# Splitting the first token tile's value-projection accumulation around the transposes and operand splitting of the opening pipeline

A Trainium2 kernel in Tile, reviewed for correctness before it was run.

## The reference

~~~python
import jax, jax.numpy as jnp
from jax import lax
import numpy as np
D_MODEL = 1024
BATCH = 1
SEQ = 1024
DEPTH = 1
DEC_BATCH = 1
DEC_SEQ = 512
PAST_LEN = 128
A_HEADS = 8
A_HEAD_DIM = 128
A_WIDTH = A_HEADS * A_HEAD_DIM
B_WIDTH = D_MODEL
CONV_WIDTH = 3
CHUNK = 64
EPS = 1e-6
F_MIN = 1e-20
SPLIT_WIDTHS = (A_WIDTH, A_WIDTH, A_WIDTH, A_WIDTH, A_WIDTH, B_WIDTH, B_WIDTH, B_WIDTH, B_WIDTH, D_MODEL, D_MODEL)
PROJ_WIDTH = sum(SPLIT_WIDTHS)
SPLIT_POINTS = tuple(sum(SPLIT_WIDTHS[:j + 1]) for j in range(len(SPLIT_WIDTHS) - 1))
kernel_name = "hgrn2_shortconv_gated_hybrid_encoder"
def _rmsnorm(x, g):
    xf = x.astype(jnp.float32)
    y = xf * lax.rsqrt(jnp.mean(xf * xf, axis=-1, keepdims=True) + EPS)
    return (y * g.astype(jnp.float32)).astype(x.dtype)
def _lower_bounds(raw):
    p = jax.nn.softmax(raw.astype(jnp.float32), axis=0)
    return jnp.cumsum(p, axis=0) - p[0:1]
def _forget(f_raw, lb):
    f_raw = f_raw.astype(jnp.float32)
    f = lb + (1.0 - lb) * jax.nn.sigmoid(f_raw)
    logf = jnp.log(jnp.maximum(f, F_MIN))
    one_minus_f = (1.0 - lb) * jax.nn.sigmoid(-f_raw)
    return logf, one_minus_f
def _to_heads(a):
    b, L, _ = a.shape
    return a.reshape(b, L, A_HEADS, A_HEAD_DIM).transpose(0, 2, 1, 3).astype(jnp.float32)
def _gla_chunk_scan(q, k, v, logf):
    b, h, L, dk = q.shape
    dv = v.shape[-1]
    n = L // CHUNK
    def to_chunks(a):
        return jnp.moveaxis(a.reshape(b, h, n, CHUNK, a.shape[-1]), 2, 0)
    qc, kc, vc, gc = to_chunks(q), to_chunks(k), to_chunks(v), to_chunks(logf)
    mask = jnp.tril(jnp.ones((CHUNK, CHUNK), dtype=bool))[:, :, None]
    def step(S, inp):
        q_, k_, v_, g_ = inp
        G = jnp.cumsum(g_, axis=2)
        diff = G[:, :, :, None, :] - G[:, :, None, :, :]
        decay = jnp.where(mask, jnp.exp(jnp.minimum(diff, 0.0)), 0.0)
        scores = jnp.einsum('bhtsk,bhsk->bhts', q_[:, :, :, None, :] * decay, k_)
        o = (jnp.einsum('bhts,bhsv->bhtv', scores, v_)
             + jnp.einsum('bhtk,bhkv->bhtv', q_ * jnp.exp(G), S))
        G_last = G[:, :, -1:, :]
        k_dec = k_ * jnp.exp(G_last - G)
        S = S * jnp.exp(G_last[:, :, 0, :])[..., None] + jnp.einsum('bhsk,bhsv->bhkv', k_dec, v_)
        return S, o
    S0 = jnp.zeros((b, h, dk, dv), jnp.float32)
    _, o = lax.scan(step, S0, (qc, kc, vc, gc))
    return jnp.moveaxis(o, 0, 2).reshape(b, h, L, dv)
def _hgrn2_bidir(q, i, f_fw, f_bw, lb_fw, lb_bw, hnorm_g):
    b, L, _ = q.shape
    qh = _to_heads(q) * (A_HEAD_DIM ** -0.5)
    vh = _to_heads(i)
    def one_direction(f_raw, lb, reverse):
        logf, one_minus_f = _forget(f_raw, lb)
        logf = _to_heads(logf)
        kh = _to_heads(one_minus_f)
        if reverse:
            flip = lambda a: jnp.flip(a, axis=2)
            return flip(_gla_chunk_scan(flip(qh), flip(kh), flip(vh), flip(logf)))
        return _gla_chunk_scan(qh, kh, vh, logf)
    o = one_direction(f_fw, lb_fw, False) + one_direction(f_bw, lb_bw, True)
    o = o * lax.rsqrt(jnp.mean(o * o, axis=-1, keepdims=True) + EPS)
    o = o * hnorm_g.astype(jnp.float32).reshape(A_HEADS, 1, A_HEAD_DIM)
    return o.transpose(0, 2, 1, 3).reshape(b, L, A_WIDTH)
def _centred_short_conv(u, w, bias):
    up = jnp.pad(u, ((0, 0), (1, 1), (0, 0)))
    return up[:, :-2] * w[0] + up[:, 1:-1] * w[1] + up[:, 2:] * w[2] + bias
def _layer(x, norm_g, w_in, lb_fw, lb_bw, hnorm_g, conv_w, conv_b, w_a, w_b, w_o):
    h = _rmsnorm(x, norm_g)
    proj = jnp.einsum('bld,de->ble', h, w_in)
    (q, f_fw, f_bw, i, z_a, c_B, c_C, c_x, z_b, g_a, g_b) = jnp.split(proj, SPLIT_POINTS, axis=-1)
    o_a = _hgrn2_bidir(q, i, f_fw, f_bw, lb_fw, lb_bw, hnorm_g).astype(x.dtype)
    p_a = jnp.einsum('ble,ed->bld', o_a * jax.nn.silu(z_a), w_a)
    conv = _centred_short_conv(c_C * c_x, conv_w, conv_b)
    p_b = jnp.einsum('ble,ed->bld', c_B * conv * jax.nn.silu(z_b), w_b)
    merged = jax.nn.sigmoid(g_a) * p_a + jax.nn.sigmoid(g_b) * p_b
    return x + jnp.einsum('bld,de->ble', merged, w_o)
def _trunk(x, norm_g, w_in, lb_fw_all, lb_bw_all, hnorm_g, conv_w, conv_b, w_a, w_b, w_o, final_g):
    for l in range(DEPTH):
        x = _layer(x, norm_g[l], w_in[l], lb_fw_all[l], lb_bw_all[l], hnorm_g[l],
                   conv_w[l], conv_b[l], w_a[l], w_b[l], w_o[l])
    return _rmsnorm(x, final_g)
def setup_inputs(seed: int = 0) -> dict:
    key = jax.random.key(seed)
    ks = jax.random.split(key, 14)
    f32 = jnp.float32
    nrm = jax.random.normal
    return {
        "x_prompt": nrm(ks[0], (BATCH, SEQ, D_MODEL), f32),
        "x_sample": nrm(ks[1], (DEC_BATCH, DEC_SEQ, D_MODEL), f32),
        "norm_g": 1.0 + 0.05 * nrm(ks[2], (DEPTH, D_MODEL), f32),
        "w_in": nrm(ks[3], (DEPTH, D_MODEL, PROJ_WIDTH), f32) * (D_MODEL ** -0.5),
        "lb_fwd": 1.0 + 0.1 * nrm(ks[4], (DEPTH, A_WIDTH), f32),
        "lb_bwd": 1.0 + 0.1 * nrm(ks[5], (DEPTH, A_WIDTH), f32),
        "hnorm_g": 1.0 + 0.05 * nrm(ks[6], (DEPTH, A_WIDTH), f32),
        "conv_w": nrm(ks[7], (DEPTH, CONV_WIDTH, B_WIDTH), f32) * (CONV_WIDTH ** -0.5),
        "conv_b": 0.02 * nrm(ks[8], (DEPTH, B_WIDTH), f32),
        "w_a": nrm(ks[9], (DEPTH, A_WIDTH, D_MODEL), f32) * (A_WIDTH ** -0.5),
        "w_b": nrm(ks[10], (DEPTH, B_WIDTH, D_MODEL), f32) * (B_WIDTH ** -0.5),
        "w_o": nrm(ks[11], (DEPTH, D_MODEL, D_MODEL), f32) * (D_MODEL ** -0.5),
        "final_g": 1.0 + 0.05 * nrm(ks[12], (D_MODEL,), f32),
    }
def reference(x_prompt, x_sample, norm_g, w_in, lb_fwd, lb_bwd, hnorm_g, conv_w, conv_b, w_a, w_b, w_o, final_g):
    lb_fw_all = _lower_bounds(lb_fwd)
    lb_bw_all = _lower_bounds(lb_bwd)
    y_prompt = _trunk(x_prompt, norm_g, w_in, lb_fw_all, lb_bw_all, hnorm_g, conv_w, conv_b, w_a, w_b, w_o, final_g)
    y_sample = _trunk(x_sample, norm_g, w_in, lb_fw_all, lb_bw_all, hnorm_g, conv_w, conv_b, w_a, w_b, w_o, final_g)
    return (y_prompt, y_sample)
_drawn_inputs = setup_inputs
def setup_inputs(seed=0):
    import zlib
    import numpy as np
    out = dict(_drawn_inputs(seed))
    spreads = {}
    factors = {'hnorm_g': 3.718, 'conv_b': 8.0}
    for name, (base, spread) in spreads.items():
        noise = np.random.default_rng([zlib.crc32(name.encode()), seed]).standard_normal(out[name].shape)
        drawn = base * np.exp(spread * noise) if base else spread * noise
        out[name] = __import__('jax').numpy.asarray(drawn.astype(out[name].dtype))
    for name, factor in factors.items():
        out[name] = (out[name] * factor).astype(out[name].dtype)
    return out
~~~

## The kernel before

This version read memory that it had not written, or went out of bounds:

~~~text
RuntimeError: Attempt to read data for sbuf tensor s2_h_92 (id: 12) accessed memory that's uninitialized
~~~

Parts that the change does not touch are left out, as marked.

~~~python
from contextlib import ExitStack
from functools import partial
import numpy as np
import concourse.bass as bass
import concourse.tile as tile
from concourse import mybir
from concourse._compat import with_exitstack
F32 = mybir.dt.float32
F32R = mybir.dt.float32r
U8 = mybir.dt.uint8
AF = mybir.ActivationFunctionType
ALU = mybir.AluOpType
PSUM = bass.MemoryType.PSUM
DRAM = bass.MemoryType.DRAM
P = 128
D = 1024
NH = 8
KT = 8
TB = 512
CPB = TB // P
Q32 = 32
EPS = 1e-6
F_MIN = 1e-20
SMALL = (1, 2, 4, 8, 16)
LEVELS = SMALL + (32, 64)
SPLIT = {n: i * NH for i, n in enumerate(("q", "ff", "fb", "i", "za", "cB", "cC", "cx", "zb", "ga", "gb"))}
WARM = 8
PASSES = ((0, 0), (0, 1), (1, 0))
def ap(t, start, dims):
    full = t[:]
    return bass.AP(full.tensor, full.offset + start, [list(full.ap[0]), *[list(d) for d in dims]])
@with_exitstack
def trunk_kernel(ctx: ExitStack, tc: tile.TileContext, xs, w, outs, masks_d, ident_d):
    nc = tc.nc
    V, A, G, T = nc.vector, nc.scalar, nc.gpsimd, nc.tensor
    load = store = nc.sync.dma_start
    const = ctx.enter_context(tc.tile_pool(name="const", bufs=1))
    dram = ctx.enter_context(tc.tile_pool(name="dram", bufs=1, space=DRAM))
    x_p, x_s = xs
    x_tiles = [x_p[i * P:(i + 1) * P, :] for i in range(8)] + [x_s[i * P:(i + 1) * P, :] for i in range(4)]
    o_tiles = [outs[0][i * P:(i + 1) * P, :] for i in range(8)] + [outs[1][i * P:(i + 1) * P, :] for i in range(4)]
    ident = const.tile([P, P], F32, name="ident")
    neghalf = const.tile([P, CPB], F32, name="neghalf")
    V.memset(neghalf, -0.5)
    def split(hi, lo, src):
        A.activation(hi, src, AF.Copy)
        V.tensor_tensor(lo, src, hi.bitcast(F32), op=ALU.subtract)
    def mm_tokens(out, lhs, parts):
        for k in range(KT):
            for n, (a, b) in enumerate(PASSES):
                T.matmul(out, lhs(k, a), parts[k // 2][b][:, k % 2, :],
                         start=k == 0 and n == 0, stop=k == KT - 1 and n == 2)
    def mm_channels(out, whl, rhs):
        for k in range(KT):
            for n, (a, b) in enumerate(PASSES):
                T.matmul(out, whl[a][:, k, :], rhs(k, b), start=k == 0 and n == 0, stop=k == KT - 1 and n == 2)
    def rsqrt(pool, t, name):
        r = pool.tile(list(t.shape), F32, name=f"rs_{name}")
        G.tensor_tensor(r, t, neghalf[:, :t.shape[-1]], op=ALU.pow)
        return r
    keep = ctx.enter_context(tc.tile_pool(name="keep", bufs=1, reuse_waits="tile"))
    def slot(pool, i):
        return [pool.tile([P, 4, TB], F32R, name=f"s{i}_{x}") for x in "hl"]
    hs_d = dram.tile([P, KT, TB], F32, name="hs_d")
    v_d = dram.tile([12, P, D], F32, name="v_d")
    zg_d = dram.tile([NH, P, 2 * TB], F32, name="zg_d")
    ws_d = dram.tile([len(SPLIT) * NH, 2, P, KT, P], F32, name="ws_d")
    wv_d = dram.tile([2, P, KT, D], F32, name="wv_d")
    fkq_d = [dram.tile([NH, P, 5, TB], F32, name=f"fkq_d{t}") for t in range(2)]
    def by_block(name):
        p, q = dram.tile([KT, P, 2 * TB], F32, name=f"{name}_p"), dram.tile([KT, P, TB], F32, name=f"{name}_s")
        return [p, q], [p[:, :, 0:TB], p[:, :, TB:2 * TB], q]
    (cz_x, cz_d), (oz_x, oz_d), (pb_x, _), (m_x, _), (ga_x, ga_d), (gb_x, gb_d) = (
        by_block(n) for n in ("cz", "oz", "pb", "m", "sga", "sgb"))
    sg_d = {"ga": ga_d, "gb": gb_d}
    def gate_value(out, z, h):
        A.activation(out, z, AF.Sigmoid)
        V.scalar_tensor_tensor(out, z, hgc[:, h:h + 1], out, op0=ALU.mult, op1=ALU.mult)
    def forget(f, k, raw, d, h):
        A.activation(f, raw, AF.Sigmoid)
        A.activation(k, raw, AF.Sigmoid, scale=-1.0)
        V.tensor_scalar(f, f, omls[d][:, h:h + 1], lbs[d][:, h:h + 1], op0=ALU.mult, op1=ALU.add)
        V.tensor_scalar_max(f, f, F_MIN)
        V.tensor_scalar_mul(k, k, omls[d][:, h:h + 1])
    def conv(out, u, j):
        n = out.shape[-1]
        V.tensor_scalar(out, u[:, 1:1 + n], cw[:, 1, j:j + 1], cb[:, j:j + 1], op0=ALU.mult, op1=ALU.add)
        V.scalar_tensor_tensor(out, u[:, 0:n], cw[:, 0, j:j + 1], out, op0=ALU.mult, op1=ALU.add)
        V.scalar_tensor_tensor(out, u[:, 2:2 + n], cw[:, 2, j:j + 1], out, op0=ALU.mult, op1=ALU.add)
    outer, right, left, order_pe = (ExitStack() for _ in range(4))
    with ExitStack() as st:
        pool = lambda name, **k: st.enter_context(tc.tile_pool(name=name, **k))
        hp = pool("htp", bufs=1, reuse_waits="tile")
        B = {n: slot(keep if i < 2 else hp, i) for i, n in enumerate(("B11", "T2", "T3", "T1", "B21", "T4", "B22"))}
        vst, p0st = ExitStack(), ExitStack()
        wv, pv = (vst.enter_context(tc.tile_pool(name=n, bufs=1)) for n in ("wv", "pv"))
        psv = vst.enter_context(tc.tile_pool(name="psv", bufs=1, space=PSUM))
        p0 = p0st.enter_context(tc.tile_pool(name="p0", bufs=2, side="right"))
        B["B12"] = [pv.tile([P, 4, TB], F32R, name=f"B12_{s}") for s in "hl"]
        xt, rn = {}, {}
        def x_load(i):
            xt[i] = p0.tile([P, D], F32, name="x_sb", bufs=5)
            load(xt[i], x_tiles[i])
        def square(i):
            ss = p0.tile([P, 1], F32, name="ss", bufs=4)
            A.activation(p0.tile([P, D], F32, name="junk", bufs=1), xt[i], AF.Square, scale=D ** -0.5, accum_out=ss)
            V.tensor_scalar_add(ss, ss, EPS)
            rn[i] = p0.tile([P, 1], F32, name="rs_x", bufs=4)
            G.tensor_tensor(rn[i], ss, neghalf[:, 0:1], op=ALU.pow)
        def scaled(i, half):
            y = xt[i][:, half * TB:(half + 1) * TB]
            V.scalar_tensor_tensor(y, y, rn[i], gain[:, half * TB:(half + 1) * TB], op0=ALU.mult, op1=ALU.mult)
        def transposed(i, half):
            tp = psv.tile([P, 4, P], F32, name="tp", bufs=4)
            for k in range(4):
                T.transpose(tp[:, k, :], xt[i][:, (4 * half + k) * P:(4 * half + k + 1) * P], ident)
            return tp
        def tile_parts(i, half, tp):
            cols = slice(i % CPB * P, (i % CPB + 1) * P)
            if i < 8:
                split(*(z[:, :, cols] for z in B[f"B{half + 1}{i // CPB + 1}"]), tp)
            else:
                t = p0.tile([P, 4, P], F32, name="hs")
                A.copy(t, tp)
                store(hs_d[:, 4 * half:4 * half + 4, cols], t)
        def mixed(k):
            t = wp.tile([P, 4, TB], F32, name="w2_raw", bufs=2)
            q = {n: t[:, i, :] for i, n in enumerate(("B11", "B12", "B21", "B22"))}
            for n in q:
                V.tensor_tensor(q[n], B[n][0][:, k, :].bitcast(F32), B[n][1][:, k, :].bitcast(F32), op=ALU.add)
            for n, x, y in (("B11", "B12", "B11"), ("B12", "B22", "B12"), ("B22", "B22", "B11"), ("B21", "B21", "B22")):
                V.tensor_tensor(q[n], q[x], q[y], op=ALU.subtract)
            for n, x in (("T2", "B22"), ("T3", "B12"), ("T1", "B11"), ("T4", "B21")):
                split(*(z[:, k, :] for z in B[n]), q[x])
        parts = [[[z[:, k % 4, :] for z in B["T1" if k < 4 else "T3"]] for k in range(KT)],
                 [[wv.tile([P, TB], F32R, name=f"v_{s}", bufs=KT) for s in "hl"] for k in range(KT)]]
        raws = {}
        def value_load(half, k):
            raws[half, k] = p0.tile([P, TB], F32, name="v_raw", bufs=8)
            c0 = SPLIT["i"] * P + half * TB
            load(raws[half, k], w["w_in"][k * P:(k + 1) * P, c0:c0 + TB])
        def value_parts(half, k):
            split(*parts[half][k], raws[half, k])
        def value_products(i, half, pp, ks):
            for k in ks:
                for m, (a, b) in enumerate(PASSES):
                    T.matmul(pp, B[f"B{k // 4 + 1}{i // CPB + 1}"][a][:, k % 4, i % CPB * P:(i % CPB + 1) * P],
                             parts[half][k][b], start=k == 0 and m == 0, stop=k == KT - 1 and m == 2)
        def bank_v():
            return psv.tile([P, TB], F32, name="pp", bufs=4)
        def values_out(i, half, pp):
            s = pv.tile([P, TB], F32, name="st", bufs=2)
            A.copy(s, pp)
            store(v_d[i, :, half * TB:(half + 1) * TB], s)
        tiles = [[0], [1], [2], [3], [4], [5, 8], [6, 9], [7, 10], [11]]
        flat = sum(tiles, [])
        def next_loads(n):
            for i in flat[len(xt):len(xt) + n]:
                x_load(i)
        order = ExitStack()
        order.enter_context(tc.manual_schedule(engines={T.engine, A.engine, V.engine}))
        next_loads(1)
        gain_row = [pv.tile([P, TB], F32, name="st", bufs=2)[0:1, :] for _ in range(2)]
        for c, g in enumerate(gain_row):
            nc.scalar.dma_start(g, w["norm_g"][:, c * TB:(c + 1) * TB])
        nc.scalar.dma_start(ident, ident_d)
        value_load(0, 0)
        value_load(0, 1)
        next_loads(1)
        for k in range(2, KT):
            value_load(0, k)
        next_loads(3)
        idle = p0.tile([P, P], F32, name="idle", bufs=1)
        V.memset(idle, 1.0)
        gain = p0.tile([P, D], F32, name="gain", bufs=1)
        def warm(n):
            for _ in range(n):
                T.matmul(psv.tile([P, 4, P], F32, name="tp", bufs=4)[:, 0, :], idle, idle, start=True, stop=True)
        def spread(c):
            g = psv.tile([P, TB], F32, name="pp", bufs=4)
            T.matmul(g, idle[0:1, :], gain_row[c], start=True, stop=True)
            return g
        warm(WARM)
        g = [spread(0), spread(1)]
        V.tensor_copy(gain[:, 0:TB], g[0])
        square(0)
        scaled(0, 0)
        t0 = transposed(0, 0)
        V.tensor_copy(gain[:, TB:], g[1])
        scaled(0, 1)
        t1 = transposed(0, 1)
        value_parts(0, 0)
        tile_parts(0, 0, t0)
        value_parts(0, 1)
        tile_parts(0, 1, t1)
        value_parts(0, 2)
        square(1)
        value_parts(0, 3)
        scaled(1, 0)
        value_parts(0, 4)
        scaled(1, 1)
        def step(i, cut):
            now, then = (tiles[i + n] if i + n < len(tiles) else [] for n in (1, 2))
            pp = bank_v()
            if i:
                for n in then:
                    square(n)
            value_products(i, 0, pp, range(cut))
            tps = [(n, half, transposed(n, half)) for n in now for half in range(2)]
            if i == 0:
                for k in range(5, KT):
                    value_parts(0, k)
            for x in tps:
                tile_parts(*x)
            next_loads(sum(map(len, tiles[:i + 2])) + 5 - len(xt))
            if i == 0:
                for n in then:
                    square(n)
            for n in then:
                scaled(n, 0)
                scaled(n, 1)
            if i > 1:
                for k in range(i - 2, KT if i == 7 else i - 1):
                    value_load(1, k)
                    value_parts(1, k)
            value_products(i, 0, pp, range(cut, KT))
            values_out(i, 0, pp)
        step(0, 6)
        for i in range(1, 8):
            step(i, 4)
        order.close()
        order.enter_context(tc.manual_schedule(engines={T.engine}))
        lbs, omls = [], []
        for name, src in (("lbb", "lb_bwd"), ("lbf", "lb_fwd")):
            raw = const.tile([P, NH], F32, name=f"raw_{name}")
            load(raw, w[src].rearrange("o (h p) -> p (o h)", p=P))
            e = const.tile([P, NH], F32, name=f"e_{name}")
            V.tensor_tensor(e, raw, raw, op=ALU.subtract)
            A.activation(e, e, AF.Exp)
            r = const.tile([P, NH], F32, name=f"r_{name}")
            V.reciprocal(r, e)
            V.tensor_tensor(r, e, r, op=ALU.mult)
            lb = const.tile([P, NH], F32, name=name)
            V.tensor_tensor(lb, r, r, op=ALU.subtract)
            oml = const.tile([P, NH], F32, name=f"om_{name}")
            V.tensor_scalar(oml, lb, -1.0, 1.0, op0=ALU.mult, op1=ALU.add)
            lbs.append(lb)
            omls.append(oml)
        hgc = const.tile([P, NH], F32, name="hgc")
        load(hgc, w["hnorm_g"].rearrange("o (h p) -> p (o h)", p=P))
        cw = const.tile([P, 3, NH], F32, name="cw")
        load(cw, w["conv_w"].rearrange("o t (j p) -> p (o t) j", p=P))
        cb = const.tile([P, NH], F32, name="cb")
        load(cb, w["conv_b"].rearrange("o (j p) -> p (o j)", p=P))
        mk_f = const.tile([P, len(SMALL) * Q32], F32, name="mk_f")
        load(mk_f, masks_d)
        mk = const.tile([P, len(SMALL), Q32], U8, name="mk")
        V.tensor_copy(mk, mk_f.rearrange("p (l c) -> p l c", c=Q32))
        p0st.close()
        rp = outer.enter_context(tc.tile_pool(name="rp", bufs=1, side="right", reuse_waits="tile"))
        cs = right.enter_context(tc.tile_pool(name="cs", bufs=1, side="right", reuse_waits="tile"))
        wp = st.enter_context(tc.tile_pool(name="wpp", bufs=1, side="right", reuse_waits="tile"))
        for n, i in enumerate((4, 5, 6, 7, 0, 1, 2, 3)):
            pp = bank_v()
            value_products(i, 1, pp, range(KT))
            values_out(i, 1, pp)
            if n in (0, 1, 3, 4):
                mixed((0, 1, None, 2, 3)[n])
        order.close()
        vst.close()
        cp, ps = pool("cp", bufs=1, reuse_waits="tile"), pool("psp", bufs=1, space=PSUM, reuse_waits="tile")
        def w2_parts(src):
            hl = [wp.tile([P, 4, P], F32R, name=f"w2_{s}", bufs=5) for s in "hl"]
            split(*hl, src)
            return hl
        def project2(n1, n2, j):
            raw = wp.tile([P, 4, TB], F32, name="w2_raw", bufs=2).rearrange("p (m a) (k c) -> p m (a k) c", m=2, c=P)
            for m, n in enumerate((n1, n2)):
                col = (SPLIT[n] + j) * P
                load(raw[:, m, :, :], w["w_in"][:, col:col + P].rearrange("(k p) c -> p k c", p=P))
            a11, a12, a21, a22 = (raw[:, m, 4 * k:4 * k + 4, :] for m in range(2) for k in range(2))
            S = cp.tile([P, 4, 4, P], F32, name="w2_S", bufs=1)
            s1, s2, s3, s4 = (S[:, i, :, :] for i in range(4))
            V.tensor_tensor(s1, a21, a22, op=ALU.add)
            V.tensor_tensor(s2, s1, a11, op=ALU.subtract)
            V.tensor_tensor(s3, a11, a21, op=ALU.subtract)
            V.tensor_tensor(s4, a12, s2, op=ALU.subtract)
            def parts(src, kept=None):
                hl = w2_parts(src)
                if kept:
                    for a, z in enumerate(hl):
                        store(ws_d[SPLIT[(n1, n2)[kept[0]]] + j, a, :, 4 * kept[1]:4 * kept[1] + 4, :], z.bitcast(F32))
                return hl
            def prod(src, b, kept=None):
                hl = parts(src, kept)
                bank = ps.tile([P, TB], F32, name="pp", bufs=8)
                for k in range(4):
                    for i, (x, y) in enumerate(PASSES):
                        T.matmul(bank, hl[x][:, k, :], B[b][y][:, k, :], start=k == 0 and i == 0, stop=k == 3 and i == 2)
                return bank
            def plus(out, src, b, t, kept=None):
                p = prod(src, b, kept)
                V.tensor_tensor(out, p, t, op=ALU.add)
                return p
            c11, c12, c21, c22 = (cp.tile([P, TB], F32, name="tmp", bufs=8) for _ in range(4))
            A.copy(c11, prod(a11, "B11", (0, 0)))
            plus(c12, s2, "T2", c11)
            plus(c21, s3, "T3", c12)
            p5 = plus(c22, s1, "T1", c21)
            V.tensor_tensor(c12, p5, c12, op=ALU.add)
            plus(c11, a12, "B21", c11, (0, 1))
            parts(a21, (1, 0))
            plus(c21, a22, "T4", c21, (1, 1))
            plus(c12, s4, "B22", c12)
            return (c11, c21), (c12, c22)
        for j in range(NH):
            for t, (q, z) in enumerate(project2("q", "za", j)):
                s = cp.tile([P, TB], F32, name="sg", bufs=4)
                A.copy(s, q)
                store(fkq_d[t][j, :, 4, :], s)
                s = cp.tile([P, TB], F32, name="sg", bufs=4)
                gate_value(s, z, j)
                store(zg_d[j, :, t * TB:(t + 1) * TB], s)
            for t, pr in enumerate(project2("ff", "fb", j)):
                for d, z in zip((1, 0), pr):
                    f = cp.tile([P, TB], F32, name="sg", bufs=4)
                    k = cp.tile([P, TB], F32, name="sk", bufs=2)
                    forget(f, k, z, d, j)
                    store(fkq_d[t][j, :, d, :], f)
                    store(fkq_d[t][j, :, 2 + d, :], k)
            cu = cp.tile([P, 2 * TB + 2], F32, name="cu")
            V.memset(ap(cu, 0, [[2 * TB + 1, 2], [1, 1]]), 0.0)
            for t, (x, c) in enumerate(project2("cx", "cC", j)):
                V.tensor_tensor(cu[:, 1 + t * TB:1 + (t + 1) * TB], x, c, op=ALU.mult)
            cv = cp.tile([P, 2 * TB], F32, name="cv")
            conv(cv, cu, j)
            for t, (b, z) in enumerate(project2("cB", "zb", j)):
                o = cv[:, t * TB:(t + 1) * TB]
                V.tensor_tensor(o, b, o, op=ALU.mult)
                s = cp.tile([P, TB], F32, name="sg", bufs=4)
                A.activation(s, z, AF.Sigmoid)
                V.tensor_tensor(s, z, s, op=ALU.mult)
                V.tensor_tensor(o, o, s, op=ALU.mult)
                store(cz_d[t][j], o)
            for half in range(2):
                cols = slice(half * TB, (half + 1) * TB)
                raw = cp.tile([P, TB], F32, name="v_raw")
                load(raw, w["w_in"][j * P:(j + 1) * P, SPLIT["i"] * P + half * TB:SPLIT["i"] * P + (half + 1) * TB])
                for a, z in enumerate(w2_parts(raw.rearrange("p (k c) -> p k c", c=P))):
                    store(wv_d[a, :, j, cols], z.rearrange("p k c -> p (k c)").bitcast(F32))
            if j == NH - 1:
                ahead = [rp.tile([P, 1024], F32, name="w_raw", bufs=2) for _ in range(2)]
                for a, z in enumerate(ahead):
                    load(z.rearrange("p (k c) -> p k c", c=P), ws_d[SPLIT["q"], a])
            for t, pr in enumerate(project2("ga", "gb", j)):
                for g, z in zip(("ga", "gb"), pr):
                    s = cp.tile([P, TB], F32, name="sg", bufs=4)
                    A.activation(s, z, AF.Sigmoid)
                    store(sg_d[g][t][j], s)
    opened = lambda stack, name, **k: stack.enter_context(tc.tile_pool(name=name, reuse_waits="tile", **k))
    with outer:
        cp = cs
        wp = opened(outer, "wps", bufs=1)
        ps_p = opened(outer, "psa", bufs=1, space=PSUM)
        gp = opened(left, "gs", bufs=1)
        ps = opened(left, "psg", bufs=1, space=PSUM)
        order_pe.enter_context(tc.manual_schedule(engines={T.engine}))
        def gtile(name, shape, bufs=1):
            return gp.tile([P, *shape], F32, name=name, bufs=bufs)
        def bank(name, bufs, shape=(CPB, P)):
            return ps.tile([P, *shape], F32, name=name, bufs=bufs)
        class Group:
            def __init__(self, h, blocks):
                self.h, self.tbs, self.n = h, blocks, len(blocks) * CPB
                self.done = []
        class Block:
            def __init__(self, group, b):
                self.g, self.b, self.tb = group, b, group.tbs[b]
                self.F, self.K, self.q = gtile("F", [2, TB], 3), gtile("K", [2, TB], 3), gtile("q", [TB], 3)
        def loaded(group, b):
            k = Block(group, b)
            src = fkq_d[k.tb][group.h]
            load(k.F, src[:, 0:2, :])
            load(k.K, src[:, 2:4, :])
            load(k.q, src[:, 4, :])
            return k
        def decays(k):
            F, K, q = k.F, k.K, k.q
            k.Q = Q = gtile("Q", [2, TB], 3)
            V.scalar_tensor_tensor(Q, ap(q, 0, [[0, 2], [1, TB]]), float(P) ** -0.5, F, op0=ALU.mult, op1=ALU.mult)
            k.kd = gtile("kd", [TB], 2)
            V.tensor_tensor(k.kd, K[:, 0, :], K[:, 1, :], op=ALU.add)
            Ts = [(F, TB)]
            while Ts[-1][1] > CPB:
                t, m = Ts[-1]
                tn = gtile(f"T{TB * 2 // m}", [2, m // 2], 1 if m // 2 > CPB else 4)
                G.tensor_tensor(tn, ap(t, 0, [[m, 2], [2, m // 2]]), ap(t, 1, [[m, 2], [2, m // 2]]), op=ALU.mult)
                Ts.append((tn, m // 2))
            k.total = Ts[-1][0]
            k.cats = []
            for hs, (t, m) in zip(LEVELS, Ts):
                nb = TB // (2 * hs)
                cat = gtile("cat", [2, TB], 8)
                k.cats.append(cat)
                kall = ap(K, TB, [[2 * hs, nb], [hs - TB, 2], [1, hs]])
                qall = ap(Q, 0, [[2 * hs, nb], [hs + TB, 2], [1, hs]])
                A.copy(ap(cat, 0, [[2 * hs, nb], [hs, 2], [1, hs]]), kall)
                A.copy(ap(cat, TB, [[2 * hs, nb], [hs, 2], [1, hs]]), qall)
                V.tensor_tensor(kall, kall, ap(t, m + 1, [[2, nb], [-m - 1, 2], [0, hs]]), op=ALU.mult)
                V.tensor_tensor(qall, qall, ap(t, 1, [[2, nb], [m - 1, 2], [0, hs]]), op=ALU.mult)
        def score_products(k, levels):
            pairs = [(k.kd, k.q)] + [(c[:, 0, :], c[:, 1, :]) for c in k.cats[:6]]
            for li in levels:
                if li % 4 == 0:
                    k.sc.append(bank("sc", 2, (4, CPB, Q32)))
                kk, qq = pairs[li]
                for c in range(CPB):
                    for s in range(4):
                        o = c * P + s * Q32
                        t = c * P + (s ^ 1) * Q32 if li == 6 else o
                        T.matmul(k.sc[-1][s * Q32:(s + 1) * Q32, li % 4, c, :], kk[:, o:o + Q32], qq[:, t:t + Q32],
                                 start=True, stop=True)
        def near_scores(k):
            k.sc = []
            score_products(k, range(4))
            k.near = near = gtile("near", [CPB, Q32])
            A.activation(near, k.sc[0][:, 0, :, :], AF.Copy, scale=float(P) ** -0.5)
            for li in range(1, 4):
# ... lines 429 to 517 left out
        gate_tile = lambda: cs.tile([P, TB], F32, name="sg", bufs=2)
        sample = {}
        def parts_from(src, shape):
            hl = [wp.tile([P, 1024], F32R, name=f"w_{s}", bufs=5).rearrange("p (a b) -> p a b", a=shape[0]) for s in "hl"]
# ... lines 522 to 524 left out
        def wide(half):
            def prepare():
                return [parts_from(wv_d[:, :, k:k + 2, half * 512:half * 512 + 512], (2, 512)) for k in range(0, KT, 2)]
            def multiply(parts):
                for c in range(CPB):
                    pp = ps_p.tile([P, TB], F32, name="pp", bufs=2)
                    mm_tokens(pp, lambda k, a: hT[k // 4][a][:, k % 4, c * P:(c + 1) * P], parts)
                    s = cp.tile([P, TB], F32, name="sg", bufs=2)
# ... lines 533 to 535 left out
        def narrow(name, h):
# ... lines 537 to 540 left out
            def multiply(whl):
                pp = ps_p.tile([P, TB], F32, name="pp", bufs=2)
# ... lines 543 to 545 left out
        def use(name, h, pp):
# ... lines 547 to 557 left out
            elif name == "cx":
                sample["cu"] = cu = cp.tile([P, TB + 2], F32, name="cu")
                V.memset(ap(cu, 0, [[TB + 1, 2], [1, 1]]), 0.0)
                A.copy(cu[:, 1:1 + TB], pp)
            elif name == "cC":
                cu = sample["cu"]
                V.tensor_tensor(cu[:, 1:1 + TB], pp, cu[:, 1:1 + TB], op=ALU.mult)
                sample["cv"] = cv = cp.tile([P, TB + 2], F32, name="cv")[:, 0:TB]
# ... lines 566 to 584 left out
        AHEAD = 3
# ... lines 586 to 653 left out
        gate_tile = lambda: io.tile([P, TB], F32, name="io")
        def operands(O, names, rows):
            def step(k):
                r = [(None, None)] * 2
                for half in range(2):
                    if half == 1 or any(n not in ("B21", "B22") for n in names):
                        t = io.tile([P, 2, TB], F32, name="io")
# ... lines 661 to 679 left out
                part("T4", b21)
            return [partial(step, k) for k in range(4)]
        def act_parts(src, *slots):
            res = []
# ... lines 684 to 690 left out
        def raw_block(src):
            raw = rp.tile([P, 1024], F32, name="w_raw", bufs=2)
            load(raw.rearrange("p (k c) -> p k c", c=P), src)
            return raw
        def wide_parts(src):
            hl = [wp.tile([P, 1024], F32R, name=f"w_{x}", bufs=5) for x in "hl"]
# ... lines 697 to 702 left out
        class Rows:
# ... lines 704 to 706 left out
            def sums(self, second):
                if self.S is None:
                    self.S = wk.tile([P, 2, 1024], F32, name="S")
# ... lines 710 to 732 left out
        def two_blocks(O, r, use, last, later):
            def prod(hl, half, n):
                bank = ps.tile([P, TB], F32, name="pw", bufs=5)
# ... lines 736 to 742 left out
            c11, c12, c21 = (wk.tile([P, TB], F32, name="c", bufs=6) for _ in range(3))
# ... lines 744 to 764 left out
        def plain(whl, act):
            pp = ps.tile([P, TB], F32, name="pw", bufs=5)
# ... lines 767 to 777 left out
        def branch_b_sample(blocks, act):
            for j, whl in blocks:
                s = io.tile([P, TB], F32, name="io")
# ... lines 781 to 783 left out
        def branch_prompt(name, O, last, finish_block, pb=None):
            s = {}
            def srcs(i):
# ... lines 787 to 789 left out
                for j in js:
                    s[j] = io.tile([P, 2, TB], F32, name="io")
                    load(s[j].rearrange("p a b -> p (a b)"), (gb_x if name == "w_b" else ga_x)[0][j])
                    if name == "w_a":
                        pb[j] = io.tile([P, 2, TB], F32, name="io")
                        load(pb[j].rearrange("p a b -> p (a b)"), pb_x[0][j])
            def use(i, m, t, c, more):
                m += 2 * i
                u = wk.tile([P, TB], F32, name="sum", bufs=2)
# ... lines 799 to 820 left out
        def branch_a_sample(blocks, act):
            for j, whl in blocks:
                both = io.tile([P, 2, TB], F32, name="io")
# ... lines 824 to 829 left out
        def output(O, last):
            xt, ss, halves = {}, {}, {}
            def srcs(i):
# ... lines 833 to 835 left out
                for n in ns:
                    xt[n], ss[n] = io.tile([P, 2, TB], F32, name="io"), wk.tile([P, 2], F32, name="ssf", bufs=4)
                    load(xt[n].rearrange("p a b -> p (a b)"), x_tiles[n])
            def use(i, m, h, c, more):
# ... lines 840 to 843 left out
                A.activation(ps.tile([P, TB], F32, name="junk"), x, AF.Square, scale=D ** -0.5, accum_out=ss[n][:, h:h + 1])
# ... lines 845 to 854 left out
        FIRST, LAST = ("B11", "T1", "T2", "T3", "T4"), ("B21", "B22")
        def first_operands(slots, rows):
            O = dict(zip(FIRST, slots))
            return O, operands(O, FIRST, rows)
        def last_operands(O, slots, rows):
            O |= dict(zip(LAST, slots))
            for step in operands(O, LAST, rows):
                step()
        at = {i: (keep if i < 2 else qp, i) for i in range(7)}
        take = lambda *ns: [slot(*at[n]) for n in ns]
# ... lines 865 to 871 left out
        fg = wk.tile([P, D], F32, name="fg")
# ... lines 873 to 892 left out
def kernel(**inputs):
# ... lines 894 to 897 left out
    def put(name, a):
        a = np.ascontiguousarray(a)
        arrays[f"in_{name}"] = a
        aps[name] = nc.dram_tensor(f"in_{name}", a.shape, mybir.dt.from_np(a.dtype), kind="ExternalInput").ap()
# ... lines 902 to 910 left out
    outs = [nc.dram_tensor(f"out_{i}", s, F32, kind="ExternalOutput").ap() for i, s in enumerate(((1024, D), (512, D)))]
# ... lines 912 to 916 left out
~~~

## The change

The opening phase normalises and transposes token tiles while it computes the value projection from high/low float32r operand pairs. For the first tile, the K loop is cut in two. The products whose weight parts are ready run first, the next tile's transposes follow, and the rest of the products come after the remaining weight parts have been split. The change moves that cut from six K slices to five, so the first run of products covers the five slices prepared in the prologue.

~~~diff
--- before.py
+++ after.py
@@ -224,9 +224,9 @@
                     value_load(1, k)
                     value_parts(1, k)
             value_products(i, 0, pp, range(cut, KT))
             values_out(i, 0, pp)
-        step(0, 6)
+        step(0, 5)
         for i in range(1, 8):
             step(i, 4)
         order.close()
         order.enter_context(tc.manual_schedule(engines={T.engine}))
~~~

## The check

The check is the build for the chip, then a run in the instruction-level simulator with its race detector on. The run must end, and the outputs must be finite and agree with the reference within bounds. The ways it can end:

A. it passes
B. a data race: two accesses to the same memory (SBUF, PSUM or DRAM) that nothing orders, a PSUM bank conflict among them
C. a semaphore race: a wait that different increments can meet, or an increment or clear that is not ordered with a wait and can change what the wait sees
D. deadlock or hang: instructions wait on each other for ever, whether the build finds the cycle, the simulator stops, or the run times out
E. NaN or inf turns up in an output or on the way
F. wrong values: finite, but they differ from the reference by more than the check allows
G. a read of memory that was never written or still holds another tile's data, or an access out of bounds
H. the build refuses the kernel: no space, an operand or instruction that the hardware rules do not allow, or a check of the builder such as low-precision accumulation
I. the chip stops the program with an error

## The review, before the run

**The earlier failure.** `s2_h` is the high half of slot 2, and the enumeration over `("B11", "T2", "T3", "T1", ...)` makes slot 2 `T3`. The first-half value weights borrow `T1` for k < 4 and `T3` for k >= 4. The prologue issues `value_parts(0, k)` for k = 0 to 4, which fills all of `T1` and only `T3[:, 0, :]`.

With cut 6, `value_products(i, 0, pp, range(cut))` read k = 5, which is `T3[:, 1, :]`. Its writer, `for k in range(5, KT): value_parts(0, k)`, comes later in the same step. No earlier write existed to depend on, so the matmul read unwritten bytes. The message matches this exactly.

**After the change.** The first run reads k = 0..4, all split in the prologue. The parts for 5, 6 and 7 are written next. `value_products(i, 0, pp, range(cut, KT))` then reads exactly 5, 6 and 7. No slice is skipped or repeated. `start` falls only on k = 0, m = 0, and `stop` only on k = 7, m = 2.

**The other operand of step 0.** Tile 0 uses columns 0..127 of `B11` for k < 4 and of `B21` for k >= 4. `tile_parts(0, 0, t0)` and `tile_parts(0, 1, t1)` write both before the step.

**Steps 1 to 7 with cut 4.** All eight first-half parts exist by the end of step 0. Step i transposes and splits the tiles in `tiles[i + 1]`, so tile i is ready one step ahead. Tiles 4 to 7 go to `B12` and `B22`, and tiles 8 to 11 go to `hs_d`.

**Engine order and deadlock.**
- T, A and V follow program order here.
- In step 0, T runs products 0..4, transposes tile 1, then runs products 5..7.
- A and V split parts 5..7 from raw tiles already requested. They then split tile 1, which needs only the transposes, then square and scale tile 2, and A finally copies `pp`.
- T's second run waits only on splits that A and V reach without needing that run. There is no cycle.

**Slots.**
- `x_sb` has five buffers. The prologue loads five tiles, and step 0 loads two more after the last reads of tiles 0 and 1. Later steps load 1, 1, 1 and 2, reaching 12.
- `v_raw` has eight buffers. Second-half loads begin in step 2, after all first-half raw tiles have been read. The ranges for i = 2..7 give k = 0,1,2,3,4 and then 5..7, so every second-half part is written.
- `st` has two buffers. Both gain rows are consumed by `spread` before `values_out` takes a slot.

**PSUM.** `tp` and `pp` each take four buffers of 2 KiB, eight banks in all. The open `pp` group spans the transposes, but those write different banks. The Trainium skill's PSUM page confines the clearing of accumulation bits to the written bank, so the partial sums for k = 0..4 survive. A reads `pp` only after the last product.

**Reuse of T1 and T3.** `mixed` overwrites them after all first-half products, and those tile reads are tracked. The second half reads `parts[1]` from `wv`. `T2` and `T4` are fully written by the four `mixed` calls before `project2` reads them. `B12` is released with `vst`, and no `project2` product uses it.

**Numerics.** The same 24 products accumulate in the same order as intended. Working the seven-product scheme through with `T4 = B21 - T2` gives the right four blocks. With depth 1 the lower bounds are exactly zero, which the `lbs` code computes. `F_MIN` bounds the forget gates, and the decay tree only multiplies them.

**Least trust.** The scan, sample and output phases are partly omitted and lie beyond the point where the simulator stopped, so an older fault there could surface now. The visible later code gives no sign of one, and the earlier version had already passed the build.

Chances: A 89%, B 2%, C 1%, D 2%, E 1%, F 2%, G 2%, H 1%, I 0%.

Forecast: A

## The result

The version passed the check.

## Why

**The boundary at k = 5 decides it.** The first-half weights live in `parts[0]`, built from `B["T1" if k < 4 else "T3"]` with index `k % 4`. The prologue calls `value_parts(0, 0)` to `value_parts(0, 4)`, so it writes four slices of `T1` and only slice 0 of `T3`.

`step(0, 5)` runs `value_products(i, 0, pp, range(cut))` over k = 0 to 4, which is 15 matmuls whose weights are all written. Next, `for k in range(5, KT):` splits slices 5, 6 and 7. The closing `value_products(i, 0, pp, range(cut, KT))` reads exactly those three in nine more matmuls.

**The earlier run confirms the cause.** With cut 6 the first run reached k = 5, which is `T3[:, 1, :]`. `T3` is slot 2, so its high half is `s2_h`, and the tool named `s2_h_92`. The writer of that slice came later in the code, so there was no earlier write for Tile to make the matmul wait on. The only change was the cut, and the new version passed.

**Why moving the boundary costs nothing in correctness.** The accumulation flags depend on k and m, not on the cut: `start=k == 0 and m == 0, stop=k == KT - 1 and m == 2`. The two ranges meet without gap or overlap, so one group of 24 products starts once and stops once.

The group stays open across `transposed(n, half)`. Those transposes write `tp` tiles and the group is in a `pp` tile, each a full 2 KiB bank. The Trainium skill's PSUM page confines the clearing of accumulation bits to the bank written.

**Engine order.** Under `tc.manual_schedule(engines={T.engine, A.engine, V.engine})` these three engines keep code order. In step 0, T's second run comes after the transposes and needs the splits of slices 5 to 7. A and V reach those splits from raw tiles requested in the prologue, before anything that needs T's second run. `values_out` is A's last act in the step, so no cycle forms.

**Reuse of the borrowed slots.** `mixed` overwrites `T1` and `T3` only after all first-half products have been issued in code. Tile therefore has the earlier reads on record and orders the writes behind them. The second half takes its weights from `wv`, so it no longer reads the borrowed slots.

**Nearby variants (not run).**
- Starting the in-step loop at 6 would leave slice 5 unwritten for the second run.
- Moving that loop below the closing `value_products` would make the second run read unwritten bytes.
- Dropping `value_parts(0, 4)` from the prologue while keeping cut 5 would fail on slice 0 of `T3`.
- A cut of 4 in step 0 should also be correct, since it reads less before the splits.

**Not settled.** The pass covers the scan, sample and output phases as a whole, but parts of their code are left out, so no line-by-line account of them is possible here. The margin by which the outputs met the bounds is not shown.

## On a chip

The pass does not show how the real activation tables and float32r products move the result. The Trainium skill's ScalarE page gives the table for sigmoid, which the gates and forget factors use, a generation budget of 40 ULP, and nothing shown says how closely the simulator follows the real table or how the silicon rounds float32r. The one `AF.Exp` in the printed code takes zeros, and its result cancels in `lb`.

## The review in hindsight

The forecast was right. The deciding step was to map the named tensor to the code: `s2_h` to slot 2, slot 2 to `T3`, and `T3` to weight slices k >= 4. The review then counted what the prologue had split: "fills all of `T1` and only `T3[:, 0, :]`". That fixed the greatest legal cut at five.

It also checked the other operand, `B11` and `B21`, for tile 0. It confirmed that the second range starts where the first ends, so the change could not merely shift the fault to another slice.

One statement rests on an inference. That "the earlier version had already passed the build" is not a line of tool output; it follows from a message about a read of uninitialised memory, since the check builds before it runs. It was used only to size the remaining risk and did not affect the outcome.

## What to carry to other kernels

When an accumulation loop is cut in two around the code that prepares its operands, list the slices written before each part and check that each part reads only slices on its list. Tile's tracking orders a read behind writes that come earlier in the code, so a writer placed later gives that read no wait, and the read finds unwritten or stale bytes. After moving such a cut, check that both ranges join without gap or overlap, and that the start and stop flags depend on the slice index and not on the cut.
